# Rescheduling the expert-projection phase: more wide blocks, separate PSUM banks for two blocks at the seam, and shifted modulation, angle and gate positions

A Trainium2 kernel in raw Bass, reviewed for correctness before it was run.

## The reference

~~~python
import jax, jax.numpy as jnp
from jax import lax
import numpy as np
D_MODEL = 1024
BATCH = 1
SEQ = 256
DEPTH = 2
RET_HEADS = 8
RET_DK = 64
RET_DV = D_MODEL // RET_HEADS
RET_CHUNK = 128
RET_ROPE_BASE = 10000.0
ATT_HD = 64
ATT_HEADS = D_MODEL // ATT_HD
ATT_KV_HEADS = 4
WINDOW = 128
ATT_BLOCK = 128
ROPE_DIMS = ATT_HD // 4
ROPE_THETA = 500000.0
PEER_HEADS = 8
PEER_NKEYS = 128
PEER_EXPERTS = PEER_NKEYS * PEER_NKEYS
PEER_QDIM = 256
PEER_TOPK = 16
PEER_CHUNK = 128
EPS = 1e-6
NEG_INF = -1e30
kernel_name = "hybrid_retention_swa_peer_adaln"
def rmsnorm(x, g):
    xf = x.astype(jnp.float32)
    y = xf * lax.rsqrt(jnp.mean(xf * xf, axis=-1, keepdims=True) + EPS)
    return (y * g.astype(jnp.float32)).astype(x.dtype)
def rotary(t, positions, n_rot, base):
    half = n_rot // 2
    inv = jnp.power(base, -jnp.arange(half, dtype=jnp.float32) * (2.0 / n_rot))
    ang = positions.astype(jnp.float32)[..., None] * inv
    cos = jnp.cos(ang)[:, :, None, :].astype(t.dtype)
    sin = jnp.sin(ang)[:, :, None, :].astype(t.dtype)
    t1 = t[..., :half]
    t2 = t[..., half:n_rot]
    rot = jnp.concatenate([t1 * cos - t2 * sin, t2 * cos + t1 * sin], axis=-1)
    if n_rot == t.shape[-1]:
        return rot
    return jnp.concatenate([rot, t[..., n_rot:]], axis=-1)
def retention(q, k, v):
    B, S, H, dk = q.shape
    dv = v.shape[-1]
    C = RET_CHUNK
    N = S // C
    dt = q.dtype
    k = k * (dk ** -0.5)
    qc = q.reshape(B, N, C, H, dk)
    kc = k.reshape(B, N, C, H, dk)
    vc = v.reshape(B, N, C, H, dv)
    log_g = jnp.log(1.0 - jnp.power(2.0, -5.0 - jnp.arange(H, dtype=jnp.float32)))
    idx = jnp.arange(C, dtype=jnp.float32)
    diff = idx[:, None] - idx[None, :]
    decay = jnp.where(diff >= 0, jnp.exp(log_g[:, None, None] * jnp.maximum(diff, 0.0)), 0.0)
    scores = jnp.einsum('bnchd,bnmhd->bnhcm', qc, kc) * decay.astype(dt)
    inner = jnp.einsum('bnhcm,bnmhe->bnche', scores, vc)
    k_w = jnp.exp(log_g[:, None] * (C - 1.0 - idx)[None, :]).astype(dt)
    kv = jnp.einsum('bnmhd,bnmhe,hm->nbhde', kc, vc, k_w)
    chunk_decay = jnp.exp(log_g * C).astype(kv.dtype)[:, None, None]
    def step(state, kv_i):
        return state * chunk_decay + kv_i, state
    _, prev = lax.scan(step, jnp.zeros((B, H, dk, dv), kv.dtype), kv)
    q_w = jnp.exp(log_g[:, None] * (idx + 1.0)[None, :]).astype(dt)
    cross = jnp.einsum('bnchd,nbhde,hc->bnche', qc, prev, q_w)
    return (inner + cross).reshape(B, S, H, dv)
def head_groupnorm(o, g):
    B, S, H, dv = o.shape
    of = o.astype(jnp.float32)
    mu = jnp.mean(of, axis=-1, keepdims=True)
    var = jnp.mean(jnp.square(of - mu), axis=-1, keepdims=True)
    y = ((of - mu) * lax.rsqrt(var + EPS)).reshape(B, S, H * dv)
    return (y * g.astype(jnp.float32)).astype(o.dtype)
def sliding_window_attention(q, k, v, sinks):
    B, S, HQ, Dh = q.shape
    HKV = k.shape[2]
    G = HQ // HKV
    L = ATT_BLOCK
    N = S // L
    qb = (q * (Dh ** -0.5)).reshape(B, N, L, HKV, G, Dh)
    kb = k.reshape(B, N, L, HKV, Dh)
    vb = v.reshape(B, N, L, HKV, Dh)
    def with_prev(t):
        prev = jnp.concatenate([jnp.zeros_like(t[:, :1]), t[:, :-1]], axis=1)
        return jnp.concatenate([prev, t], axis=2)
    kk = with_prev(kb)
    vv = with_prev(vb)
    s = jnp.einsum('bnqhgd,bnkhd->bnhgqk', qb, kk).astype(jnp.float32)
    qi = jnp.arange(L)[:, None]
    ki = jnp.arange(2 * L)[None, :]
    rel = qi + L - ki
    kpos = jnp.arange(N)[:, None, None] * L - L + ki[None]
    valid = (rel >= 0)[None] & (rel < WINDOW)[None] & (kpos >= 0)
    s = jnp.where(valid[None, :, None, None], s, NEG_INF)
    sink = sinks.astype(jnp.float32).reshape(1, 1, HKV, G, 1, 1)
    m = jnp.maximum(jnp.max(s, axis=-1, keepdims=True), sink)
    p = jnp.exp(s - m)
    p = p / (jnp.sum(p, axis=-1, keepdims=True) + jnp.exp(sink - m))
    o = jnp.einsum('bnhgqk,bnkhd->bnqhgd', p.astype(v.dtype), vv)
    return o.reshape(B, S, HQ * Dh)
def token_mixer(h, positions, w_in, ret_gn_g, sinks, w_out):
    B, S, _ = h.shape
    widths = (RET_HEADS * RET_DK, RET_HEADS * RET_DK, RET_HEADS * RET_DV, RET_HEADS * RET_DV,
              ATT_HEADS * ATT_HD, ATT_KV_HEADS * ATT_HD, ATT_KV_HEADS * ATT_HD, D_MODEL, D_MODEL)
    cuts = [int(c) for c in np.cumsum(widths)[:-1]]
    proj = h @ w_in
    rq, rk, rv, rg, aq, ak, av, gate_a, gate_b = jnp.split(proj, cuts, axis=-1)
    rq = rotary(rq.reshape(B, S, RET_HEADS, RET_DK), positions, RET_DK, RET_ROPE_BASE)
    rk = rotary(rk.reshape(B, S, RET_HEADS, RET_DK), positions, RET_DK, RET_ROPE_BASE)
    ro = retention(rq, rk, rv.reshape(B, S, RET_HEADS, RET_DV))
    ya = head_groupnorm(ro, ret_gn_g) * jax.nn.silu(rg)
    aq = rotary(aq.reshape(B, S, ATT_HEADS, ATT_HD), positions, ROPE_DIMS, ROPE_THETA)
    ak = rotary(ak.reshape(B, S, ATT_KV_HEADS, ATT_HD), positions, ROPE_DIMS, ROPE_THETA)
    yb = sliding_window_attention(aq, ak, av.reshape(B, S, ATT_KV_HEADS, ATT_HD), sinks)
    merged = jax.nn.sigmoid(gate_a) * ya + jax.nn.sigmoid(gate_b) * yb
    return merged @ w_out
def peer(h, wq, k1, k2, u, v):
    B, S, D = h.shape
    H, K, half = PEER_HEADS, PEER_TOPK, PEER_QDIM // 2
    q = (h @ wq).reshape(B, S, H, PEER_QDIM)
    s1 = jnp.einsum('bshd,hnd->bshn', q[..., :half], k1).astype(jnp.float32)
    s2 = jnp.einsum('bshd,hnd->bshn', q[..., half:], k2).astype(jnp.float32)
    v1, i1 = lax.top_k(s1, K)
    v2, i2 = lax.top_k(s2, K)
    cand = (v1[..., :, None] + v2[..., None, :]).reshape(B, S, H, K * K)
    cand_idx = (i1[..., :, None] * PEER_NKEYS + i2[..., None, :]).reshape(B, S, H, K * K)
    top_s, pos = lax.top_k(cand, K)
    experts = jnp.take_along_axis(cand_idx, pos, axis=-1)
    gates = jax.nn.softmax(top_s, axis=-1).astype(h.dtype)
    n_chunk = (B * S) // PEER_CHUNK
    hx = h.reshape(n_chunk, PEER_CHUNK, D)
    ex = experts.reshape(n_chunk, PEER_CHUNK, H * K)
    gx = gates.reshape(n_chunk, PEER_CHUNK, H * K)
    def one_chunk(args):
        xc, ec, gc = args
        act = jax.nn.gelu(jnp.einsum('td,tkd->tk', xc, u[ec]), approximate=False)
        return jnp.einsum('tk,tkd->td', act * gc, v[ec])
    y = lax.map(one_chunk, (hx, ex, gx))
    return y.reshape(B, S, D)
def setup_inputs(seed: int = 0) -> dict:
    key = jax.random.key(seed)
    ks = jax.random.split(key, 18)
    D = D_MODEL
    in_w = 2 * RET_HEADS * RET_DK + 2 * RET_HEADS * RET_DV + ATT_HEADS * ATT_HD + 2 * ATT_KV_HEADS * ATT_HD + 2 * D
    nrm = jax.random.normal
    x = nrm(ks[0], (BATCH, SEQ, D), jnp.float32)
    c = nrm(ks[1], (BATCH, D), jnp.float32)
    positions = (jnp.arange(SEQ, dtype=jnp.int32)[None, :]
                 + jax.random.randint(ks[2], (BATCH, 1), 0, 1024, dtype=jnp.int32))
    ada_w = nrm(ks[3], (DEPTH, D, 6 * D), jnp.float32) * (0.2 * D ** -0.5)
    ada_b = nrm(ks[4], (DEPTH, 6 * D), jnp.float32) * 0.1
    norm1_g = 1.0 + 0.05 * nrm(ks[5], (DEPTH, D), jnp.float32)
    norm2_g = 1.0 + 0.05 * nrm(ks[6], (DEPTH, D), jnp.float32)
    w_in = nrm(ks[7], (DEPTH, D, in_w), jnp.float32) * D ** -0.5
    ret_gn_g = 1.0 + 0.05 * nrm(ks[8], (DEPTH, RET_HEADS * RET_DV), jnp.float32)
    sinks = 0.5 * nrm(ks[9], (DEPTH, ATT_HEADS), jnp.float32)
    w_out = nrm(ks[10], (DEPTH, D, D), jnp.float32) * D ** -0.5
    peer_wq = nrm(ks[11], (DEPTH, D, PEER_HEADS * PEER_QDIM), jnp.float32) * D ** -0.5
    peer_k1 = nrm(ks[12], (DEPTH, PEER_HEADS, PEER_NKEYS, PEER_QDIM // 2), jnp.float32) * (PEER_QDIM // 2) ** -0.5
    peer_k2 = nrm(ks[13], (DEPTH, PEER_HEADS, PEER_NKEYS, PEER_QDIM // 2), jnp.float32) * (PEER_QDIM // 2) ** -0.5
    peer_u = nrm(ks[14], (DEPTH, PEER_EXPERTS, D), jnp.float32) * D ** -0.5
    peer_v = nrm(ks[15], (DEPTH, PEER_EXPERTS, D), jnp.float32) * PEER_HEADS ** -0.5
    final_g = 1.0 + 0.05 * nrm(ks[16], (D,), jnp.float32)
    return {"x": x, "c": c, "positions": positions, "ada_w": ada_w, "ada_b": ada_b,
            "norm1_g": norm1_g, "norm2_g": norm2_g, "w_in": w_in, "ret_gn_g": ret_gn_g,
            "sinks": sinks, "w_out": w_out, "peer_wq": peer_wq, "peer_k1": peer_k1,
            "peer_k2": peer_k2, "peer_u": peer_u, "peer_v": peer_v, "final_g": final_g}
def reference(x, c, positions, ada_w, ada_b, norm1_g, norm2_g, w_in, ret_gn_g, sinks, w_out,
              peer_wq, peer_k1, peer_k2, peer_u, peer_v, final_g):
    cond = jax.nn.silu(c)
    for l in range(DEPTH):
        mod = cond @ ada_w[l] + ada_b[l]
        sh1, sc1, g1, sh2, sc2, g2 = jnp.split(mod, 6, axis=-1)
        h = rmsnorm(x, norm1_g[l]) * (1.0 + sc1[:, None]) + sh1[:, None]
        x = x + g1[:, None] * token_mixer(h, positions, w_in[l], ret_gn_g[l], sinks[l], w_out[l])
        h = rmsnorm(x, norm2_g[l]) * (1.0 + sc2[:, None]) + sh2[:, None]
        x = x + g2[:, None] * peer(h, peer_wq[l], peer_k1[l], peer_k2[l], peer_u[l], peer_v[l])
    return rmsnorm(x, final_g)
_drawn_inputs = setup_inputs
def setup_inputs(seed=0):
    import zlib
    import numpy as np
    out = dict(_drawn_inputs(seed))
    spreads = {}
    factors = {'norm1_g': 5.647, 'norm2_g': 5.557, 'ret_gn_g': 8.0, 'sinks': 32.762}
    for name, (base, spread) in spreads.items():
        noise = np.random.default_rng([zlib.crc32(name.encode()), seed]).standard_normal(out[name].shape)
        drawn = base * np.exp(spread * noise) if base else spread * noise
        out[name] = __import__('jax').numpy.asarray(drawn.astype(out[name].dtype))
    for name, factor in factors.items():
        out[name] = (out[name] * factor).astype(out[name].dtype)
    return out
~~~

## The kernel before

This version passed the check below.

Parts that the change does not touch are left out, as marked.

~~~python
from contextlib import ExitStack
import concourse.bass as bass
import concourse.mybir as mybir
import numpy as np
F32 = mybir.dt.float32
F32R = mybir.dt.float32r
F16 = mybir.dt.float16
I32 = mybir.dt.int32
U32 = mybir.dt.uint32
U16 = mybir.dt.uint16
ALU = mybir.AluOpType
ACT = mybir.ActivationFunctionType
AX_X = mybir.AxisListType.X
ds = bass.ds
P = 128
D = 1024
SEQ = 256
DEPTH = 2
EPS = 1e-6
KC = D // P
TB = SEQ // P
RH, RDK, RDV = 8, 64, 128
AH, AKV, AHD = 16, 4, 64
ATT_SCALE = AHD ** -0.5
RSTD_FACTOR = -0.5 / D
LOW_AT = 4
PH, NKEYS, TOPK = 8, 128, 16
UNITS = TB * PH
NARROW = TOPK // 2
N_CAND = TOPK + (TOPK - 1) * NARROW
REMOVED = -3.0e38
C_RQ, C_RK, C_RV, C_AQ, C_AK, C_AV, C_GB, C_GA, C_RG = 0, 4, 8, 16, 24, 26, 28, 36, 44
V_HALF = 512
N_WIN = 52
N_ROT = 9
GA_RAW = 41
N_WOUT, N_WQ, N_U, N_V = KC, 2 * PH, NKEYS, NKEYS
B_WIN = 0
B_WOUT = B_WIN + N_WIN
B_WQ = B_WOUT + N_WOUT
B_U = B_WQ + N_WQ
B_V = B_U + N_U
N_TOKEN = C_AQ - C_RV + C_GB - C_AV
E_WIN = N_WIN - N_TOKEN
E_WQ, E_U, E_ALL = E_WIN, E_WIN + N_WQ, E_WIN + N_WQ + N_U
N_BLOCKS = B_V + N_V
RING = 4
LONG = 16
N_MOD = 6 * KC
SH1, SC1, G1, SH2, SC2, G2 = range(0, N_MOD, KC)
MOD_FIRST = 2 * KC
MOD_GROUP = 4
MOD_WQ = tuple(B_WQ + m for m in (1, 2, 3, 4, 5, 6, 8, 10, 12, 14))
MOD_AT = ((16, 18, 19, 21, 23, 25, 27, 30, 31, 32, 33, 37, 38, 39, 40, 41, 42, 43, 44, 45, 47, 49, 51, 52, 53, 54) + MOD_WQ,
          (5, 7, 9, 11, 12, 13, 14, 16, 18, 19, 21, 23, 25, 27, 29, 30, 31, 32, 42, 43, 47, 49, 51, 52) + MOD_WQ[:8])
ROTATE_AT = ((9, 10, 11, 12), (4, 6, 8, 10))
SWAP_BEHIND = ((12, 12, 14, 15), (5, 7, 9, 11))
RET_AT = (14, 10)
ANGLE_AT = 13
PE_GROUP = 3
MOD_WIN = tuple(len(at) for at in MOD_AT)
MOD_V_AT = ((86, 92, 98, 104, 110, 116) + tuple(N_U + m for m in (4, 10, 60, 119, 120, 124)), ())
MOD_L = (MOD_FIRST, MOD_FIRST + MOD_WIN[0] + len(MOD_V_AT[0]))
assert MOD_L[1] + MOD_WIN[1] + len(MOD_V_AT[1]) == DEPTH * N_MOD
assert MOD_L[1] == N_MOD + 2 * KC and not MOD_WIN[0] % 2
V_COPIES = 5
SWAPS = 4
BATCH = 8
POOL_TOK, ACT_TOK = 3, 4
GATE_SCALE = 1024.0
N_SPARSE = 40
DENSE = SEQ - N_SPARSE
N_GATE = DENSE // BATCH
N_PICK = PH * TOPK
SP_GROUPS = P // N_SPARSE
SP_STEPS = -(-N_PICK // SP_GROUPS)
SP_PICKS = SP_GROUPS * SP_STEPS
SP_ROWS = SP_GROUPS * N_SPARSE
TAIL = slice(P // 2, P)
SP_SLOTS = 4
SPREAD_AT = 19
TOK_AT = 7
DOT_FIRST, MIX_FIRST, SP_SUM_AT = 2, 61, 120
SP_ACT_AT = 60
N_NARROW = 6
W_PJ = 0
W_DS = W_PJ + N_WIN * SEQ
DW = SEQ + P
W_PT0 = W_DS
W_HF = W_DS + RH * DW
W_SQ = W_HF + KC * SEQ
W_JUNK = W_SQ
W_ROT = W_SQ + 1024
W_DECAY = W_SQ + KC * SEQ
W_S0 = W_DECAY
W_PT1 = W_DECAY
W_TRIG = W_DECAY + RH * DW
W_MASK = W_TRIG + 4 * SEQ
W_VTOK = W_MASK + 2 * P
VW = D + AKV * AHD
W_S1 = W_VTOK + TB * VW
assert W_PT1 + AH * 2 * P == W_MASK and W_S1 + AH * 2 * P <= NKEYS * SEQ
W_QT = 0
W_KT = W_DECAY
W_MOD_WQ = W_KT + 2 * PH * NKEYS
assert W_MOD_WQ + 2 * D <= W_MASK
W_SCORE = 28672
assert NKEYS * DENSE <= W_SCORE
UNIT_BLOCKS = 5
Q_FIRST = 7
N_EARLY = N_WQ - Q_FIRST
N_U1 = UNIT_BLOCKS * UNITS - N_EARLY
TURN_AT = N_U1 + 2
G_FIRST = N_U1 + 5
TOK_COPY_AT = N_U1 - 3
M_PROD = N_U1 + 6
N_PROD = N_U - M_PROD
FIRST_U = range(TOK_AT - 1, N_U1)
LATE_U = range(81, 123)
WIDE_U = tuple(FIRST_U) + tuple(LATE_U)
assert G_FIRST < LATE_U[0] and N_U1 % 4 == 3 and LATE_U[0] % 4 == 1 and (LATE_U[-1] + 1) % 4 == 3
EU = (1, 6, 7, 0)
def wide(l, m):
    return l > 0 and (2 <= m < C_RV or C_AQ <= m < C_AV or C_GB <= m < GA_RAW)
def evicted(m):
    if m >= B_WQ:
        return E_WQ + m - B_WQ
    return m - (C_AQ - C_RV) * (m >= C_AQ) - (C_GB - C_AV) * (m >= C_GB)
def score_heads(j):
    h = 8 * (j // 4) + 4 * (j % 2) + 2 * (j // 2 % 2)
    return h, h + 1
def unit_at(i):
    pair, half, one = i // 4, i // 2 % 2, i % 2
    return PH * half + 2 * pair + one, 2 * pair + half
def gate_after(b):
    return G_FIRST + b * 50 // N_GATE
def dot_at(j):
    return DOT_FIRST + 57 * j // (SP_STEPS - 1)
def mix_at(j):
    return MIX_FIRST + 57 * j // (SP_STEPS - 1)
K_ID, K_ONE, K_IOTA = 0, 128, 256
K_FR, K_FA, K_EPS = 384, 385, 386
K_SEL = 388
K_ALL = K_SEL + N_SPARSE
V_N1, V_N2, V_GN, V_FIN = 0, 16, 32, 48
V_ADAB = 56
V_SINK = V_ADAB + DEPTH * N_MOD
V_C = V_SINK + DEPTH * AH
V_ALL = V_C + KC
TWO_PI_1 = 6.28125
TWO_PI_2 = float(np.float32(2 * np.pi - 6.28125))
TWO_PI_3 = float(np.float32(2 * np.pi - 6.28125 - np.float64(np.float32(2 * np.pi - 6.28125))))
MAGIC = 12582912.0
PI_SAFE = 3.1415925
def ge(eng, sem, value):
    if isinstance(value, int) and value <= 0:
        return
# ... lines 158 to 177 left out
def build(nc, x, c, positions, consts, decay, mask, vectors, ada, win, wout, wq, keys, u, v, u_rows, out):
    ctx = ExitStack()
    with ctx:
        def sb(name, shape, dt=F32):
            return ctx.enter_context(nc.sbuf_tensor(name, shape, dt))
        def sem(name):
            return ctx.enter_context(nc.semaphore(name))
# ... lines 185 to 208 left out
        row16 = sb("row16", [P, SEQ], F16)
        neg = sb("neg", [P, N_GATE, ACT_TOK])
        cond_t = sb("cond_t", [P, KC])
        spare = sb("spare", [P, 2 * SP_PICKS + 3 * SP_STEPS])
        number16 = sb("number16", [P, TOPK], F16)
        ps = ctx.enter_context(nc.psum_tensor("ps", [P, 8, 512], F32))
        trig_dram = nc.dram_tensor("trig_scratch", [P, 4 * SEQ], F32, kind="Internal").ap()
# ... lines 216 to 300 left out
        hot1_ready, hot2_pool, hot2_act, hot2_dve, gate_mat, gate_used = map(sem, (
            "hot1_ready", "hot2_pool", "hot2_act", "hot2_dve", "gate_mat", "gate_used"))
        ones_ready, score_used, producted = map(sem, ("ones_ready", "score_used", "producted"))
        phi_ready, plo_ready = map(sem, ("phi_ready", "plo_ready"))
        y_done, y_low, ulow_copied, sq_paired = map(sem, ("y_done", "y_low", "ulow_copied", "sq_paired"))
# ... lines 306 to 311 left out
        EV = E_ALL
        bank = lambda b: ps[:, b, :]
        E, M, Y = (0, 1), (2, 3), (4, 5, 6, 7)
        YC = (1, 0, 2, 3, 4, 5, 6, 7)
        def home(m):
            return (M if m < 2 or C_AQ <= m < C_AQ + 2 else E)[m % 2]
        block = ctx.enter_context(nc.Block())
        @block.sync
        def _(sp):
# ... lines 321 to 331 left out
            def swap(l, g):
                c, half = (2 * g, RDK // 2) if g < 4 else (C_AQ + 2 * (g - 4), AHD // 8)
                ge(sp, rotated, N_ROT * l + g - 1)
                sp.wait_ge(out_taken, l * EV + evicted(c + 1) + 1)
                for at in (0, half, RDK, RDK + half):
                    to = at + half if at % RDK == 0 else at - half
                    sp.dma_start(rot_tmp[to:to + half, g % 2], pj[at:at + half, c:c + 2, :]).then_inc(swap_in[g % 2], 16)
            def mods_first(g, which):
                for a in range(2):
# ... lines 341 to 369 left out
            srcs = [(N_WIN, lambda l, m: win[l, m]), (N_WOUT, lambda l, m: wout[l, m]),
                    (N_WQ, lambda l, m: wq[l, m]), (N_U, lambda l, m: u[l, m]), (N_V, lambda l, m: v[l, m])]
            for l in range(DEPTH):
                base = l * N_BLOCKS
                for q, (count, src) in enumerate(srcs):
                    first = 0
                    def mods_behind(n):
                        for k in range(2, MOD_WIN[l]):
                            if n == MOD_AT[l][k - 2] + 5:
                                mod_load(MOD_L[l] + k, MOD_AT[l][k] >= B_WQ + Q_FIRST)
                    if q == 0:
                        if l:
                            for j in range(RING):
                                load(src, 0, j, base, l)
                            sp.wait_ge(block_done, l * N_BLOCKS)
                            sp.wait_ge(row_used, 2 * SP_STEPS * l)
                            for a in range(2):
                                mod_load(MOD_L[l] + a)
                            sp.wait_ge(trig_out, 16)
                            sp.dma_start(words(W_TRIG, 4 * SEQ), trig_dram).then_inc(trig_in, 16)
                        for m in range(RING if l else KC, N_WIN):
                            if m == (RING if l else KC + 2):
                                sp.dma_start(words(W_DECAY, RH * DW), decay).then_inc(tables_in, 16)
                                sp.dma_start(mask_t, mask).then_inc(tables_in, 16)
                                if l == 0:
                                    for a in range(2):
                                        mod_load(MOD_FIRST + a)
                            load(src, m // RING, m % RING, base, l)
                            mods_behind(m)
                            if l == 0 and m == ANGLE_AT + 7:
                                sp.wait_ge(trig_made, 2)
                                sp.dma_start(trig_dram, words(W_TRIG, 4 * SEQ)).then_inc(trig_out, 16)
                            for g in range(N_ROT):
                                if m == (SWAP_BEHIND[l][g] if g < 4 else C_AQ + 2 * (g - 4) + 5):
                                    swap(l, g)
                        first = N_WIN // RING
                    if q == 1:
                        for k in range(N_WOUT):
                            load(src, k // RING, k % RING, base, l)
                            mods_behind(B_WOUT + k)
                        first = N_WOUT // RING
                    if q == 2:
                        for m in range(N_WQ):
                            load(src, m // RING, m % RING, base, l)
                            mods_behind(B_WQ + m)
                        first = N_WQ // RING
                    def mods_beside(at):
                        for k in range(len(MOD_V_AT[l])):
                            if at == (MOD_V_AT[l][k - 2] + 5 if k > 1 else 4 * SPREAD_AT):
                                mod_load_v(MOD_L[l] + MOD_WIN[l] + k)
                    if q == 4:
                        for m in range(N_V):
                            load(src, m // RING, m % RING, base, l)
                            mods_beside(N_U + m)
                        first = N_V // RING
                    if q == 3:
# ... lines 426 to 433 left out
                        for g in range(SP_GROUPS):
                            sp.dma_start(spread[N_SPARSE * g:N_SPARSE * (g + 1)],
                                         picked[P - N_SPARSE:P, :, SP_STEPS * g:SP_STEPS * (g + 1)]).then_inc(picks_spread, 16)
                        for m in range(RING * SPREAD_AT, N_U):
                            load(src, m // RING, m % RING, base, l)
                            mods_beside(m)
                        first = N_U // RING
                    if first < count // RING:
                        with sp.Fori(first, count // RING) as i:
# ... lines 443 to 453 left out
        def _(pool):
# ... lines 455 to 458 left out
            for l in range(DEPTH):
# ... lines 460 to 464 left out
                def hot(b):
                    if b >= 2:
                        pool.wait_ge(gate_mat, N_GATE * l + b - 1)
                    for t in range(POOL_TOK):
                        col = ds(b * BATCH + t, 1)
                        last = nc.gpsimd.tensor_scalar(hot2[:, b % 2, t, :], iota, rt[:, 1, col], rt[:, 2, col],
                                                       ALU.is_equal, ALU.mult)
                    last.then_inc(hot2_pool, 1)
                for b in range(N_GATE):
                    hot(b)
                pool.wait_ge(picks_spread, 16 * SP_GROUPS * (l + 1))
                pool.wait_ge(gate_mat, N_GATE * (l + 1))
                for j in range(2 * SP_STEPS):
                    if j >= SP_SLOTS:
# ... lines 479 to 486 left out
        def _(act):
# ... lines 488 to 492 left out
            def take(n, dst, func, m):
                act.wait_ge(block_done, n + 1)
                nc.scalar.activation(dst, bank(home(m))[:, 0:SEQ], func).then_inc(out_taken, 1)
            act.wait_ge(c_in, 16)
            nc.scalar.activation(sig, cond[:], ACT.Sigmoid).then_inc(sig_c, 1)
# ... lines 498 to 536 left out
            def take_eight(n, dst):
                act.wait_ge(block_done, n + KC)
                for a in range(KC // 2):
                    nc.scalar.copy(dst[:, 2 * a:2 * a + 2, :], bank(4 + a).rearrange("p (a t) -> p a t", a=2)).then_inc(out_taken, 2)
            for l in range(DEPTH):
                norm(2 * l, SH1, l * N_BLOCKS)
# ... lines 543 to 602 left out
                for m in range(N_WIN):
# ... lines 604 to 614 left out
                    elif not (C_RV <= m < C_AQ or C_AV <= m < C_GB):
                        if wide(l, m - 1):
                            act.wait_ge(out_taken, l * EV + evicted(m))
                        take(n, pj[:, m:m + 1, :], func, m)
                    if l == 0 and m == ANGLE_AT + 3:
                        turn_angles(1)
                    if m in (11, 15):
# ... lines 622 to 647 left out
                    if m in (41, 42):
                        gb = pj[:, C_GB + 4 * (m - 41):C_GB + 4 * (m - 40), :]
                        act.wait_ge(out_taken, l * EV + evicted(GA_RAW))
                        nc.scalar.activation(gb, gb, ACT.Sigmoid).then_inc(gates_in, 1)
                    if m == 43:
# ... lines 653 to 678 left out
                def fill(g):
                    lo, hi = M_PROD + 4 * g, min(M_PROD + 4 * g + 4, N_U)
                    nc.scalar.copy(acts[:, lo:hi, :].rearrange("p m (h t) -> p (m h) t", h=2),
                                   ones[:, 0:DENSE // 2].unsqueeze(1).broadcast_to([P, 2 * (hi - lo), DENSE // 2])
                                   ).then_inc(ones_ready, 1)
                def hot(b):
                    if b >= 2:
                        act.wait_ge(gate_mat, N_GATE * l + b - 1)
                    for t in range(ACT_TOK):
                        o = hot2[:, b % 2, POOL_TOK + t, :]
# ... lines 689 to 698 left out
                def round_pair(m, s):
                    nc.scalar.copy(pair_hi[s][:, 0:2, 0:nd], acts[:, ds(m, 2), 0:nd]).then_inc(phi_ready, 1)
                nd = DENSE
                n_fill = (N_PROD + 3) // 4
                nc.scalar.activation(small[:, 0, 3, 0:1], eps, ACT.Gelu)
                for m in range(N_U):
                    n = l * N_BLOCKS + B_U + m
                    for b in range(N_GATE):
                        if gate_after(b) - 1 == m:
                            if b == 0:
                                act.wait_ge(choices_ready, 2 * (l + 1))
                            hot(b)
                    if m == N_U - 1:
                        act.wait_ge(gate_used, N_GATE * (l + 1))
                        round_pair(0, 0)
                    round_hi(n + 2, (n + 2) % RING)
                    act.wait_ge(block_done, n + 1)
                    if m in WIDE_U:
                        nc.scalar.copy(p_both[:, 1, m % 2, 0:nd], bank(EU[m % 4])[:, nd:2 * nd]).then_inc(ulow_copied, 1)
                    if m - 1 in FIRST_U:
                        nc.scalar.activation(acts[:, m - 1:m, 0:nd], bank(EU[(m - 1) % 4])[:, 0:nd], ACT.Gelu).then_inc(out_taken, 1)
                    if m - 1 in LATE_U:
                        act.wait_ge(producted, l * N_PROD + m - M_PROD - 2)
                        nc.scalar.activation(acted[:, (m - 1) % 2:(m - 1) % 2 + 1, 0:nd], bank(EU[(m - 1) % 4])[:, 0:nd],
                                             ACT.Gelu).then_inc(out_taken, 1)
                    if m < M_PROD:
                        o = acts[:, m:m + 1, 0:nd]
                    else:
                        if m >= M_PROD + 2 and m not in LATE_U:
                            act.wait_ge(producted, l * N_PROD + m - M_PROD - 1)
                        o = acted[:, m % 2:m % 2 + 1, 0:nd]
                    if m not in WIDE_U:
                        nc.scalar.activation(o, bank(E[m % 2])[:, 0:nd], ACT.Gelu).then_inc(out_taken, 1)
                    if m == 2:
                        copy_scores(3)
                    if m in (TOK_COPY_AT, TOK_COPY_AT + 1):
                        half = m - TOK_COPY_AT
                        if half == 0:
                            act.wait_ge(tok_turned, l + 1)
                            act.wait_ge(score_used, l + 1)
                        nc.scalar.copy(h_own[TAIL, 512 * half:512 * (half + 1)], bank(M[half])[TAIL]).then_inc(tok_copied, 1)
                    if 8 <= m < 8 + 4 * n_fill and m % 4 == 0:
                        fill((m - 8) // 4)
                    if m == N_U1 - 1:
                        act.wait_ge(shifted, l + 1)
                        nc.scalar.activation(res[:, 2, :, :], res[:, 2, :, :], ACT.Exp).then_inc(exped, 1)
                def outputs(i, end=False):
                    for j in range(RING):
                        m = RING * i + j
                        n = l * N_BLOCKS + B_V + m
                        if j % 2 == 0 and not (end and j):
                            act.wait_ge(block_done, n)
                            round_pair(m + 2, 1 - j // 2)
                        if not (end and (j == 3 or j == 2 and l == DEPTH - 1)):
                            round_hi(n + 2, (j + 2) % RING)
                act.wait_ge(producted, (l + 1) * N_PROD)
                st.loop(SP_ACT_AT // RING, 0, outputs)
                act.wait_ge(row_used, 2 * SP_STEPS * l + SP_STEPS)
                nc.scalar.activation(dots, dots, ACT.Gelu).then_inc(sp_gelu, 1)
                st.loop(N_V // RING - 1, 0, outputs, first=SP_ACT_AT // RING)
                root_table()
# ... lines 760 to 763 left out
        def _(dve):
# ... lines 765 to 870 left out
            for l in range(DEPTH):
# ... lines 872 to 935 left out
                def merge(g):
                    rg, ga = (pj[:, c + 2 * g:c + 2 * g + 2, :] for c in (C_RG, C_GA))
                    r2, h2 = ro[:, 2 * g:2 * g + 2, :], hf[:, 2 * g:2 * g + 2, :]
                    dve.wait_ge(gates_in, 3 * (l + 1))
                    dve.wait_ge(out_taken, l * EV + evicted(C_RG + 2 * g + 1) + 1)
                    dve.wait_ge(gn_scaled, 4 * l + g + 1)
                    st.link(tt(rg, rg, ga, ALU.mult))
# ... lines 943 to 956 left out
                def add_wide(m):
                    at = [j for j in range(N_WIN) if wide(l, j)].index(m)
                    dve.wait_ge(wide_copied, at + 1)
                    tt(pj[:, m, :], pj[:, m, :], bank(home(m))[:, 0:SEQ], ALU.add).then_inc(out_taken, 1)
                for m in range(N_WIN):
                    n = l * N_BLOCKS + m
# ... lines 963 to 1088 left out
                def hot(b):
                    if b >= 2:
                        dve.wait_ge(gate_mat, N_GATE * l + b - 1)
                    if b == 0:
                        dve.wait_ge(choices_ready, 2 * (l + 1))
# ... lines 1094 to 1101 left out
                def weigh(b, products):
                    if b == 0:
                        dve.wait_ge(ones_ready, (l + 1) * ((N_PROD + 3) // 4))
                        dve.wait_ge(out_taken, l * EV + E_U + M_PROD)
                    else:
                        dve.wait_ge(gate_used, N_GATE * l + b)
                    dve.wait_ge(gate_mat, N_GATE * l + b + 1)
                    if products:
                        dve.wait_ge(producted, l * N_PROD + products)
                    a8 = acts[:, :, b * BATCH:(b + 1) * BATCH].rearrange("p i (h t) -> p i h t", h=2)
                    g8 = ps[:, 2 + 2 * (b % 2):4 + 2 * (b % 2), :].rearrange("p h (t i) -> p i h t", t=BATCH // 2)
                    tt(a8, a8, g8, ALU.mult).then_inc(gate_used, 1)
                def product(m, weighed):
                    dve.wait_ge(out_taken, l * EV + E_U + m + 1)
                    if weighed:
                        dve.wait_ge(gate_used, N_GATE * l + weighed)
                    tt(acts[:, m, 0:nd], acts[:, m, 0:nd], acted[:, m % 2, 0:nd], ALU.mult).then_inc(producted, 1)
                def low_pair(m):
                    s = m // 2 % 2
# ... lines 1121 to 1151 left out
                def mod_beside(at):
                    if at in MOD_V_AT[l]:
                        k = MOD_V_AT[l].index(at)
                        dve.wait_ge(mod_in2[k % 2], 16 * (len(MOD_V_AT[0]) // 2 * l + k // 2 + 1))
                        mod_block(MOD_L[l] + MOD_WIN[l] + k, mod_ring2[:, k % 2, :])
                weighed = products = 0
# ... lines 1158 to 1197 left out
                product(N_U - 1, weighed)
                dve.wait_ge(producted, (l + 1) * N_PROD)
                n0 = l * N_BLOCKS + B_V
                def add_low(p):
# ... lines 1202 to 1232 left out
                for k in range(KC):
# ... lines 1234 to 1237 left out
                    to = xT[:, k, 0:nd]
                    stt(to, bank(YC[k])[:, 0:nd], mod[:, l, G2 + k:G2 + k + 1], to, ALU.mult, ALU.add).then_inc(x_ready, 1)
                if l + 1 < DEPTH:
                    low((l + 1) * N_BLOCKS, 0)
# ... lines 1242 to 1245 left out
        def _(pe):
            mm, turn = nc.tensor.matmul, nc.tensor.transpose
            def project(n, e, j, both=False, nd=SEQ, behind=2, to=None, then=None):
                s = j % 2
                pe.wait_ge(hi_ready, n + 1)
                if e is not None:
                    ge(pe, out_taken, e - behind + 1)
                full = bank(E[s] if to is None else to)
                o = full[:, 0:nd]
                for k in range(KC):
                    w = w_hi[:, s, P * k:P * (k + 1)]
# ... lines 1257 to 1259 left out
                    else:
                        mm(o, w, h_hi[:, k, 0:nd], start=(k == 0), stop=False)
                        mm(o, w, h_lo[:, k, 0:nd], start=False, stop=False)
                pe.wait_ge(lo_ready, n + 1)
                for k in range(KC):
                    last = mm(o, w_lo[:, s, P * k:P * (k + 1)], h_hi[:, k, 0:nd], start=False, stop=(k == KC - 1),
                              skip_group_check=both)
                if then:
# ... lines 1268 to 1296 left out
            def project_pair(q, n, e):
# ... lines 1298 to 1304 left out
                pe.wait_ge(hi_ready, n + 2)
                ge(pe, out_taken, e)
                pe.wait_ge(lo_ready, n + 1)
                for k in range(KC):
# ... lines 1309 to 1325 left out
            def project_wide(l, m, j, after_wide=True, first=FIRST_U[0], halves=0):
                s, n = j % 2, l * N_BLOCKS + B_U + m
                pe.wait_ge(hi_ready, n + 1)
                pe.wait_ge(out_taken, l * EV + E_U + m - 2)
                o = bank(EU[j % 4])
                for k in range(KC):
                    mm(o[:, 0:2 * DENSE].rearrange("p (a t) -> p a t", a=2), w_hi[:, s, P * k:P * (k + 1)], h_both[:, :, k, 0:DENSE],
                       start=(k == 0), stop=False, skip_group_check=True)
                pe.wait_ge(lo_ready, n + 1)
                for k in range(KC):
                    last = mm(o[:, 0:DENSE], w_lo[:, s, P * k:P * (k + 1)], h_hi[:, k, 0:DENSE], start=False, stop=False,
                              skip_group_check=True)
                if after_wide:
                    pe.wait_ge(ulow_copied, l * len(WIDE_U) + halves + m - first)
                    last = add_half(j - 1)
                last.then_inc(block_done, 1)
            def stage_wide(l):
                with pe.Fori(0, (N_U1 - TOK_AT) // LONG) as i:
                    for j in range(LONG):
                        project_wide(l, TOK_AT + LONG * i + j, TOK_AT + j)
            def square_sum(q, k):
                pe.wait_ge(sq_ready, KC * q + k + 1)
                last = mm(bank(E[1])[:, 0:SEQ], ones, sq[:, k, :], start=(k == 0), stop=(k == KC - 1))
                if k == KC - 1:
                    last.then_inc(ssq_ready, 1)
            def square_sums(q):
                for k in (0, 2, 6, 4, 7):
                    if k < 6:
                        pe.wait_ge(sq_paired, 3 * (q - 1) + k // 2 + 1)
                    square_sum(q, k)
            pe.wait_ge(small_in, 16)
            for k in range(KC):
                square_sum(0, k)
            first_scales(PE_GROUP)
            for l in range(DEPTH):
                if l:
                    project_pair(2 * l, l * N_BLOCKS, l * EV)
                else:
                    project_eight()
                def project_v(m):
                    n = l * N_BLOCKS + m
                    s, f, q = m % 2, (m - C_RV) // 4, (m - C_RV) % 4
                    o = [bank(b) for b in (M, E)[f]]
                    def part(t, c, w, h):
                        return mm(o[t], h[:, 2 * q + c, P * t:P * (t + 1)], w[:, s, V_HALF * c:V_HALF * (c + 1)],
                                  start=(q == 0 and c == 0 and w is w_hi and h is h_hi),
                                  stop=(q == 3 and c == 1 and w is w_lo))
                    pe.wait_ge(hi_ready, n + 1)
                    for t in range(TB):
                        if l and q == 0:
                            pe.wait_ge(out_taken, l * EV + (C_RV - 1 if f else 1) + t)
                        for c in range(2):
                            part(t, c, w_hi, h_hi)
# ... lines 1379 to 1436 left out
                def att_score(b, i):
                    w = P * (b + 1)
                    q = TB * l + b
                    if b == 0 and i == 0:
                        pe.wait_ge(rotated, N_ROT * (l + 1))
                        pe.wait_ge(ret_decayed, RH * (l + 1))
                    if b or i:
                        pe.wait_ge(att_masked, 8 * q + 2 * i)
                    for j in range(2):
# ... lines 1446 to 1504 left out
                for k in range(N_WOUT):
# ... lines 1506 to 1531 left out
                    last.then_inc(block_done, 1)
                pe.wait_ge(out_taken, l * EV + E_WIN)
                square_sums(2 * l + 1)
                project_pair(2 * l + 1, l * N_BLOCKS + B_WQ, l * EV + E_WQ)
                def scores(pair):
                    if pair == 0:
                        pe.wait_ge(keys_in, 16 * (l + 1))
                    pe.wait_ge(out_taken, l * EV + E_WQ + 4 * pair + 4)
                    for g in (2 * pair, 2 * pair + 1):
                        if g >= 2:
# ... lines 1542 to 1547 left out
                for m in range(2, N_WQ):
                    project(l * N_BLOCKS + B_WQ + m, l * EV + E_WQ + m if m >= 4 else None, m % RING)
                    if m in (5, 9, 13):
                        scores((m - 5) // 4)
                for m in range(2):
                    project(l * N_BLOCKS + B_U + m, l * EV + E_U + m, m % RING, nd=DENSE)
                scores(3)
                def turn_tokens():
# ... lines 1556 to 1562 left out
                for m in range(2, TOK_AT - 1):
                    project(l * N_BLOCKS + B_U + m, l * EV + E_U + m, m % RING, nd=DENSE)
                project_wide(l, TOK_AT - 1, TOK_AT - 1, after_wide=False)
                turn_tokens()
                stage_wide(l)
                def gate(b):
                    g = N_GATE * l
                    if b >= 2:
                        pe.wait_ge(gate_used, g + b - 1)
                    pe.wait_ge(hot1_ready, g + b + 1)
                    pe.wait_ge(hot2_dve, g + b + 1)
                    pe.wait_ge(hot2_act, g + b + 1)
                    pe.wait_ge(hot2_pool, g + b + 1)
                    for h in range(2):
                        for t in range(BATCH // 2):
                            o = bank(2 + 2 * (b % 2) + h)[:, P * t:P * (t + 1)]
                            k = BATCH // 2 * h + t
                            for c in (1, 0):
                                last = mm(o, hot2h[:, b % 2, k, c, :], hot1h[:, b % 2, k // 2, :, k % 2], start=(c == 1), stop=(c == 0))
                    last.then_inc(gate_mat, 1)
                def last_half():
                    pe.wait_ge(ulow_copied, l * len(WIDE_U) + len(FIRST_U))
                    return add_half(FIRST_U[-1])
                def last_late_half():
                    pe.wait_ge(ulow_copied, (l + 1) * len(WIDE_U))
                    return add_half(LATE_U[-1])
                for m in range(N_U1, N_U):
                    after_first, after_late = m - FIRST_U[-1], m - LATE_U[-1]
                    if m in LATE_U:
                        project_wide(l, m, m, m > LATE_U[0], LATE_U[0], len(FIRST_U))
                    else:
                        project(l * N_BLOCKS + B_U + m, l * EV + E_U + m, m % RING, nd=DENSE,
                                behind=3 if after_first in (1, 2) or after_late in (1, 2) else 2,
                                then=last_half if after_first == 1 else last_late_half if after_late == 1 else None)
                    if m == TURN_AT:
                        pe.wait_ge(gates_ready, l + 1)
                        pe.wait_ge(score_copied, 8 * (l + 1))
                        pe.wait_ge(tok_copied, 2 * (l + 1))
                        for a in range(3):
                            for t in range(TB):
                                o = bank(M[a // 2])[:, SEQ * (a % 2) + P * t:SEQ * (a % 2) + P * (t + 1)]
                                last = turn(o, res[:, a, PH * t:PH * (t + 1), :].rearrange("p a k -> p (a k)"), ident)
                        last.then_inc(choice_turned, 1)
                    for b in range(N_GATE):
                        if gate_after(b) == m:
                            if b == 0:
                                pe.wait_ge(choices_ready, 2 * (l + 1))
                            gate(b)
                nd = DENSE
                def part_y(j, c, which):
                    pp, vv = ((pair_hi, w_hi), (pair_lo, w_hi), (pair_hi, w_lo))[which]
                    return mm(bank(YC[c])[:, 0:nd], vv[:, j % 2, P * c:P * (c + 1)], pp[j // 2][:, j % 2, 0:nd],
                              start=False, stop=False, skip_group_check=True)
                def both_y(j, c, begin):
                    return mm(bank(YC[c])[:, 0:2 * nd].rearrange("p (a t) -> p a t", a=2), w_hi[:, j % 2, P * c:P * (c + 1)],
                              (h_both[:, :, j - 2, 0:nd] if j >= 2 else p_both[:, j, :, 0:nd]), start=begin, stop=False, skip_group_check=True)
                def outputs_y(i, blocks, first=False, last_ones=False):
                    for j in range(blocks):
                        m = RING * i + j
                        n = l * N_BLOCKS + B_V + m
                        begin = first and j == 0
                        pe.wait_ge(hi_ready, n + 1)
                        if j % 2 == 0:
                            pe.wait_ge(plo_ready, l * (N_V // 2) + i * (RING // 2) + j // 2 + 1)
                        p = m - (N_V - N_NARROW) if last_ones else -1
                        if p >= 0:
                            held = (2 * p - 2, 2 * p - 1) if p else ()
                            for which in range(3):
                                if which == 2:
# ... lines 1632 to 1639 left out
                        else:
                            for c in (2, 3, 4, 5, 6, 7, 0, 1):
                                if begin and c == 0:
                                    pe.wait_ge(out_taken, l * EV + E_U + N_U)
                                both_y(j, c, begin)
                            pe.wait_ge(lo_ready, n + 1)
# ... lines 1646 to 1648 left out
                def sum_mixed():
                    pe.wait_ge(row_used, 2 * SP_STEPS * (l + 1))
                    for c in range(KC):
                        mm(bank(YC[c])[:, 2 * nd:2 * nd + N_SPARSE], mixed[:, P * c:P * (c + 1)], sel[0:SP_ROWS], start=False, stop=False,
                           skip_group_check=True)
                outputs_y(0, RING, first=True)
# ... lines 1655 to 1669 left out
def constants():
# ... lines 1671 to 1681 left out
    con[:SP_ROWS, K_SEL:K_SEL + N_SPARSE] = np.tile(np.eye(N_SPARSE), (SP_GROUPS, 1))
# ... lines 1683 to 1690 left out
def kernel(x, c, positions, ada_w, ada_b, norm1_g, norm2_g, w_in, ret_gn_g, sinks, w_out,
# ... lines 1692 to 1741 left out
    for name, a in ins.items():
        a = np.ascontiguousarray(a)
        arrays[f"in_{name}"] = a
        args.append(nc.dram_tensor(f"in_{name}", a.shape, mybir.dt.from_np(a.dtype), kind="ExternalInput").ap())
    out = nc.dram_tensor("out", (P, KC, SEQ), F32, kind="ExternalOutput").ap()
# ... lines 1747 to 1751 left out
~~~

## The change

The change tightens the schedule around the expert projection. It starts the late wide blocks at 77 instead of 81. It gives two of the narrow blocks between the wide runs PSUM banks of their own, so that TensorE can run up to four blocks ahead of ScalarE there. It also spreads the modulation blocks over quieter positions, computes the angles earlier, and packs the gate matmuls slightly closer.

~~~diff
--- before.py
+++ after.py
@@ -50,17 +50,17 @@
 SH1, SC1, G1, SH2, SC2, G2 = range(0, N_MOD, KC)
 MOD_FIRST = 2 * KC
 MOD_GROUP = 4
 MOD_WQ = tuple(B_WQ + m for m in (1, 2, 3, 4, 5, 6, 8, 10, 12, 14))
-MOD_AT = ((16, 18, 19, 21, 23, 25, 27, 30, 31, 32, 33, 37, 38, 39, 40, 41, 42, 43, 44, 45, 47, 49, 51, 52, 53, 54) + MOD_WQ,
+MOD_AT = ((16, 18, 19, 21, 23, 25, 27, 28, 30, 31, 32, 33, 37, 38, 39, 40, 41, 42, 43, 44, 45, 47, 49, 51, 52, 53) + MOD_WQ,
           (5, 7, 9, 11, 12, 13, 14, 16, 18, 19, 21, 23, 25, 27, 29, 30, 31, 32, 42, 43, 47, 49, 51, 52) + MOD_WQ[:8])
 ROTATE_AT = ((9, 10, 11, 12), (4, 6, 8, 10))
 SWAP_BEHIND = ((12, 12, 14, 15), (5, 7, 9, 11))
 RET_AT = (14, 10)
-ANGLE_AT = 13
+ANGLE_AT = 8
 PE_GROUP = 3
 MOD_WIN = tuple(len(at) for at in MOD_AT)
-MOD_V_AT = ((86, 92, 98, 104, 110, 116) + tuple(N_U + m for m in (4, 10, 60, 119, 120, 124)), ())
+MOD_V_AT = ((84, 88, 92, 96, 100, 104, 108, 112, 116) + tuple(N_U + m for m in (4, 31, 60)), ())
 MOD_L = (MOD_FIRST, MOD_FIRST + MOD_WIN[0] + len(MOD_V_AT[0]))
 assert MOD_L[1] + MOD_WIN[1] + len(MOD_V_AT[1]) == DEPTH * N_MOD
 assert MOD_L[1] == N_MOD + 2 * KC and not MOD_WIN[0] % 2
 V_COPIES = 5
@@ -115,10 +115,11 @@
 TOK_COPY_AT = N_U1 - 3
 M_PROD = N_U1 + 6
 N_PROD = N_U - M_PROD
 FIRST_U = range(TOK_AT - 1, N_U1)
-LATE_U = range(81, 123)
+LATE_U = range(77, 123)
 WIDE_U = tuple(FIRST_U) + tuple(LATE_U)
+SEAM_BANK = {N_U1 + 2: 2, N_U1 + 3: 3}
 assert G_FIRST < LATE_U[0] and N_U1 % 4 == 3 and LATE_U[0] % 4 == 1 and (LATE_U[-1] + 1) % 4 == 3
 EU = (1, 6, 7, 0)
 def wide(l, m):
     return l > 0 and (2 <= m < C_RV or C_AQ <= m < C_AV or C_GB <= m < GA_RAW)
@@ -132,9 +133,9 @@
 def unit_at(i):
     pair, half, one = i // 4, i // 2 % 2, i % 2
     return PH * half + 2 * pair + one, 2 * pair + half
 def gate_after(b):
-    return G_FIRST + b * 50 // N_GATE
+    return G_FIRST + b * 49 // N_GATE
 def dot_at(j):
     return DOT_FIRST + 57 * j // (SP_STEPS - 1)
 def mix_at(j):
     return MIX_FIRST + 57 * j // (SP_STEPS - 1)
@@ -395,9 +396,9 @@
                                     for a in range(2):
                                         mod_load(MOD_FIRST + a)
                             load(src, m // RING, m % RING, base, l)
                             mods_behind(m)
-                            if l == 0 and m == ANGLE_AT + 7:
+                            if l == 0 and m == ANGLE_AT + 12:
                                 sp.wait_ge(trig_made, 2)
                                 sp.dma_start(trig_dram, words(W_TRIG, 4 * SEQ)).then_inc(trig_out, 16)
                             for g in range(N_ROT):
                                 if m == (SWAP_BEHIND[l][g] if g < 4 else C_AQ + 2 * (g - 4) + 5):
@@ -717,9 +718,10 @@
                         nc.scalar.copy(p_both[:, 1, m % 2, 0:nd], bank(EU[m % 4])[:, nd:2 * nd]).then_inc(ulow_copied, 1)
                     if m - 1 in FIRST_U:
                         nc.scalar.activation(acts[:, m - 1:m, 0:nd], bank(EU[(m - 1) % 4])[:, 0:nd], ACT.Gelu).then_inc(out_taken, 1)
                     if m - 1 in LATE_U:
-                        act.wait_ge(producted, l * N_PROD + m - M_PROD - 2)
+                        if m > M_PROD + 2:
+                            act.wait_ge(producted, l * N_PROD + m - M_PROD - 2)
                         nc.scalar.activation(acted[:, (m - 1) % 2:(m - 1) % 2 + 1, 0:nd], bank(EU[(m - 1) % 4])[:, 0:nd],
                                              ACT.Gelu).then_inc(out_taken, 1)
                     if m < M_PROD:
                         o = acts[:, m:m + 1, 0:nd]
@@ -727,9 +729,9 @@
                         if m >= M_PROD + 2 and m not in LATE_U:
                             act.wait_ge(producted, l * N_PROD + m - M_PROD - 1)
                         o = acted[:, m % 2:m % 2 + 1, 0:nd]
                     if m not in WIDE_U:
-                        nc.scalar.activation(o, bank(E[m % 2])[:, 0:nd], ACT.Gelu).then_inc(out_taken, 1)
+                        nc.scalar.activation(o, bank(SEAM_BANK.get(m, E[m % 2]))[:, 0:nd], ACT.Gelu).then_inc(out_taken, 1)
                     if m == 2:
                         copy_scores(3)
                     if m in (TOK_COPY_AT, TOK_COPY_AT + 1):
                         half = m - TOK_COPY_AT
@@ -1348,9 +1350,9 @@
                 last = mm(bank(E[1])[:, 0:SEQ], ones, sq[:, k, :], start=(k == 0), stop=(k == KC - 1))
                 if k == KC - 1:
                     last.then_inc(ssq_ready, 1)
             def square_sums(q):
-                for k in (0, 2, 6, 4, 7):
+                for k in (0, 2, 4, 6, 7):
                     if k < 6:
                         pe.wait_ge(sq_paired, 3 * (q - 1) + k // 2 + 1)
                     square_sum(q, k)
             pe.wait_ge(small_in, 16)
@@ -1591,9 +1593,10 @@
                     if m in LATE_U:
                         project_wide(l, m, m, m > LATE_U[0], LATE_U[0], len(FIRST_U))
                     else:
                         project(l * N_BLOCKS + B_U + m, l * EV + E_U + m, m % RING, nd=DENSE,
-                                behind=3 if after_first in (1, 2) or after_late in (1, 2) else 2,
+                                behind=3 if after_first in (1, 2) or after_late in (1, 2) else 4 if after_first in (3, 4, 5, 6) else 2,
+                                to=SEAM_BANK.get(m),
                                 then=last_half if after_first == 1 else last_late_half if after_late == 1 else None)
                     if m == TURN_AT:
                         pe.wait_ge(gates_ready, l + 1)
                         pe.wait_ge(score_copied, 8 * (l + 1))
@@ -1606,8 +1609,9 @@
                     for b in range(N_GATE):
                         if gate_after(b) == m:
                             if b == 0:
                                 pe.wait_ge(choices_ready, 2 * (l + 1))
+                                pe.wait_ge(out_taken, l * EV + E_U + N_U1 + 4)
                             gate(b)
                 nd = DENSE
                 def part_y(j, c, which):
                     pp, vv = ((pair_hi, w_hi), (pair_lo, w_hi), (pair_hi, w_lo))[which]
~~~

## The check

The check is the build for the chip, then a run in the instruction-level simulator with its race detector on. The run must end, and the outputs must be finite and agree with the reference within bounds. The ways it can end:

A. it passes
B. a data race: two accesses to the same memory (SBUF, PSUM or DRAM) that nothing orders, a PSUM bank conflict among them
C. a semaphore race: a wait that different increments can meet, or an increment or clear that is not ordered with a wait and can change what the wait sees
D. deadlock or hang: instructions wait on each other for ever, whether the build finds the cycle, the simulator stops, or the run times out
E. NaN or inf turns up in an output or on the way
F. wrong values: finite, but they differ from the reference by more than the check allows
G. a read of memory that was never written or still holds another tile's data, or an access out of bounds
H. the build refuses the kernel: no space, an operand or instruction that the hardware rules do not allow, or a check of the builder such as low-precision accumulation
I. the chip stops the program with an error

## The review, before the run

Constants: `N_U1` = 5·16 − 9 = 71, `TURN_AT` = 73, `G_FIRST` = 76, `M_PROD` = 77, `N_PROD` = 51. `FIRST_U` is 6..70, the new `LATE_U` is 77..122, and `SEAM_BANK` is {73: 2, 74: 3}. The asserts hold: 76 < 77, 71 % 4 = 3, 77 % 4 = 1, 123 % 4 = 3.

**Least trusted place: PSUM banks 2 and 3 at blocks 73 and 74.** These are the `M` banks. At `m == TURN_AT`, which is 73, PE transposes the choices into `bank(M[a // 2])`. For a = 0, 1 that fills bank 2 columns 0:512; for a = 2 it fills bank 3 columns 0:256.

- Block 73 now goes to bank 2 columns 0:216. The turn follows it directly in PE's stream and rewrites those columns.
- ScalarE reads block 73 with `bank(SEAM_BANK.get(m, E[m % 2]))[:, 0:nd]` once `block_done` arrives.
- The waits before the turn are `gates_ready`, `score_copied` and `tok_copied`. Their visible ScalarE feeders are the `Exp` at m = 70, the score copies and the token copies at m = 68, 69. None implies that the Gelu of 73 has run; a wait on `out_taken` ≥ E_U + 74 would be needed.
- Block 74 goes to bank 3 straight after the turn. Its `behind=4` gives a wait for E_U + 71, and it also waits for `hi_ready`, which ScalarE raises. Neither says that the transposed choices in bank 3 have been copied out.
- PE waits for `choices_ready` only at gate 0, behind block 76. So block 74's write and the copy after `choice_turned` are unordered, on the same bank and the same columns.
- The new wait `E_U + N_U1 + 4` (blocks 0..74 taken) protects blocks 73 and 74 from gate 0, but comes after both overlaps.

Before the change these blocks sat in banks 1 and 0, so the turn had banks 2 and 3 to itself. The Trainium skill's PSUM page says that two engines on one bank and quadrant must be kept apart by semaphore, so this is both a race and a bank conflict. The values would also go wrong: block 73 could read transposed choices, and the choice data could be replaced by projection sums.

**Other banks at the seam.**
- 71 (bank 1) waits for blocks through 68, the last user of bank 1. 72 (bank 0) waits through 69; 67 used bank 0.
- 75 (bank 1) waits for E_U + 72, so block 71 is taken. 76 (bank 0) waits for E_U + 73, so block 72 is taken.
- 77 and 78 use banks 6 and 7, last held by 69 and 70. 79 and 80 use banks 0 and 1, and their waits cover 76 and 75. Safe.
- The token copies out of banks 2 and 3 precede the Gelu of 69 in ScalarE's order, so block 73 does not collide with them.

**`acted` slots.** The Gelu of 77 and 78 needs no earlier product. At m = 80 the wait is for 1 product, which frees slot 1 for block 79. `if m > M_PROD + 2` skips only values −1 and 0. For l = 1 the previous layer's products were awaited before its output phase. Safe.

**Modulation counts.** `MOD_AT[0]` still has 26 + 10 = 36 entries and `MOD_V_AT[0]` has 9 + 3 = 12. `MOD_L[1]` = 64, and 64 + 24 + 8 = 96. In the second ring each refill trails the use of its slot by 5 blocks, for example entry 9 loads at 117 and is used at 132. Safe.

**Square sums.** Reordering to 0, 2, 4, 6, 7 keeps start on 0 and stop on 7, and all waits are monotone. Safe.

**Angles.** The store to `trig_dram` stays at block 20 (8 + 12) and still waits for `trig_made`. The temporaries of the earlier angle work are not shown, which leaves a small doubt.

**Gates.** The last gate is 76 + 26·49 // 27 = 123, inside the loop. Block 74 needs no gate, so the new wait cannot deadlock.

Chances: A 4%, B 87%, C 1%, D 2%, E 1%, F 4%, G 0.5%, H 0.4%, I 0.1%.

Forecast: B.

## The result

The version failed with a data race.

~~~text
PsumBankConflict: PSUM bank conflict (core 0): Activation READ(ps) and the earlier PE WRITE(ps) both use PSUM bank 2, partitions 0-31, and nothing orders them: the earlier instruction is PE instruction #3314 and engine Activation is only synchronized with PE instructions through #3310. Two engines may not access one 2048-byte PSUM bank within the same 32-partition quadrant at the same time, reads included and whether or not their bytes overlap (here partitions 0-127 on PE and 0-127 on Activation): the bank is one single-ported RAM per partition and the hardware does not arbitrate. On trn2 the NEFF runs to completion and NRT reports TRAINIUM_NC_ERROR_TYPE_PSUM_COLLISION (NRT_EXEC_COMPLETED_WITH_ERR, code 1004), a colliding read can return corrupted data and a colliding Activation or DVE write is mostly dropped; measured for every pairing of a PE write, an Activation read or write and a DVE read or write in one block, clean across quadrants and across banks. Order the two with a semaphore wait, or put them on different banks. (neuron-cc's scheduler fences such pairs, in a pass concourse does not run; Tile serializes the accesses to each PSUM bank.)
Prior Instruction I-14506 :  PE Matmult out=[dt.float32@ps_set+1408:[[4096, 128], [1, 128]]] in=[dt.float32@con_set:[[428, 128], [1, 128]], dt.float32@hot1_set+384:[[2048, 128], [1, 128]]] start_tensor_calc=True stop_tensor_calc=True is_transpose=True tile_size=(128, 128) tile_position=(0, 0) 
Current Instruction I-3479 : ACT Activation wait:S[block_done]>=150 out=[dt.float32@big_set+15768:[[32768, 128], [1, 216]]] in=[dt.float32@ps_set+1024:[[4096, 128], [1, 216]], 0, 1, 0] func=ActivationFunctionType.Gelu  update:S[out_taken]++1
~~~

## The repair

A later version passed the same check. Against the failing version:

~~~diff
--- before.py
+++ after.py
@@ -112,19 +112,19 @@
 N_U1 = UNIT_BLOCKS * UNITS - N_EARLY
 TURN_AT = N_U1 + 2
 G_FIRST = N_U1 + 5
 TOK_COPY_AT = N_U1 - 3
 M_PROD = N_U1 + 6
 N_PROD = N_U - M_PROD
 FIRST_U = range(TOK_AT - 1, N_U1)
 LATE_U = range(77, 123)
 WIDE_U = tuple(FIRST_U) + tuple(LATE_U)
-SEAM_BANK = {N_U1 + 2: 2, N_U1 + 3: 3}
+SEAM_BANK = {N_U1 + 2: 4, N_U1 + 3: 5}
 assert G_FIRST < LATE_U[0] and N_U1 % 4 == 3 and LATE_U[0] % 4 == 1 and (LATE_U[-1] + 1) % 4 == 3
 EU = (1, 6, 7, 0)
 def wide(l, m):
     return l > 0 and (2 <= m < C_RV or C_AQ <= m < C_AV or C_GB <= m < GA_RAW)
 def evicted(m):
     if m >= B_WQ:
         return E_WQ + m - B_WQ
     return m - (C_AQ - C_RV) * (m >= C_AQ) - (C_GB - C_AV) * (m >= C_GB)
 def score_heads(j):
~~~

## Why

The fault is `SEAM_BANK = {N_U1 + 2: 2, N_U1 + 3: 3}` meeting the transposes at `TURN_AT = N_U1 + 2`. `N_U1` is 71, so block 73 accumulates in bank 2. In the same trip of PE's loop, right after `project`, the branch `if m == TURN_AT` transposes the choices into `bank(M[a // 2])`, and `M = (2, 3)`.

The message fits this by count.

- The Activation waits for `block_done` ≥ 150. `B_U` is 52 + 8 + 16 = 76, so in layer 0 block 73 has n = 149, and ScalarE waits for n + 1 = 150.
- Its output offset 15768 is 73 · 216, the row of `acts` for block 73.
- Its input `ps_set+1024` is the start of bank 2, at 512 floats per bank.
- The PE instruction is a transpose to `ps_set+1408`, which is bank 2, column 384. `SEQ * (a % 2) + P * t` gives 384 at a = 1, t = 1, the fourth and last transpose into bank 2.
- ScalarE is synchronized through PE #3310, and the conflict is with #3314. If #3310 is the matmul that raises `block_done` for block 73, the fourth transpose after it is #3314.

In code order, PE finishes block 73, raises `block_done`, waits for `gates_ready`, `score_copied` and `tok_copied`, and then transposes. ScalarE wakes on `block_done` and reads bank 2. Nothing visible before the turn waits for the `out_taken` of block 73: block 73's own wait, with `behind=4`, reaches only E_U + 70. The added wait for `E_U + N_U1 + 4` stands at gate 0, behind block 76, which is too late.

The reported pair touches disjoint columns. The first transpose, to columns 0:128, can overwrite bytes that ScalarE still has to read, so a true overwrite is possible as well as a bank conflict.

The repair changes one line, to `SEAM_BANK = {N_U1 + 2: 4, N_U1 + 3: 5}`. PE and ScalarE both take the bank from this table, so both sides move together. The turn keeps banks 2 and 3 to itself, and the wide blocks use banks 1, 6, 7 and 0. The next visible writer of banks 4 and 5 is gate 1, since `gate` uses `2 + 2 * (b % 2) + h`. Gate 1 comes after gate 0 in PE's stream, and gate 0 has already waited until blocks 0 to 74 were taken. The wait that was too late for banks 2 and 3 is therefore early enough for gate 1's reuse of banks 4 and 5. This is a cure: the conflict is removed, not hidden.

The repair keeps the new modulation positions, `ANGLE_AT`, the order of the square sums, the start of `LATE_U` and the gate spacing. The passing run shows that they did not have to be undone.

Block 74 in bank 3 looks open to a second overlap with the transposed choices, but the run stopped at bank 2 and the code that copies the choices out is left out. Some earlier uses of banks 4 and 5 are also left out, so their safety rests on the passing run.

## On a chip

Yes, it can do harm. The Trainium skill's PSUM page says that hardware does not arbitrate a bank and quadrant that two engines access at the same time: such a run ends with status 1004 and colliding reads mostly return wrong data. By the code, even without a simultaneous access, one of the first two transposes, if it wins the race, replaces columns of block 73 before the Gelu reads them; this was not run on a chip.

## The review in hindsight

The forecast was B, and the review named the pair that the tool reported: the transposes at block 73 and ScalarE's Gelu of block 73, both in bank 2. The step that decided it was to evaluate `SEAM_BANK` and `TURN_AT` to the same block number and place the turn directly behind `project` in PE's stream. It then asked of each wait before the turn whether it implied that block 73 had been read, and found none that did.

It also saw that the new wait at gate 0 "comes after both overlaps". The second overlap, block 74 in bank 3, was not reported and remains an inference. The repaired version keeps the waits and banks of blocks 71, 72 and 75 to 80, which the review closed as safe, and passes; the point about the token copies and block 73 no longer arises there. No real flaw appears in the argument.

## What to carry to other kernels

When a block is moved to another PSUM bank, list every writer and reader of the new bank between the block's matmuls and its evacuation, including one-off work such as transposes in the same loop trip. An engine's own program order does not protect a reader on another engine: the next writer of that bank needs a wait ahead of it that implies that the evacuation has run. A wait that covers the evacuation does nothing for a reuse of the bank that stands before it in the writer's stream. By the skill's PSUM page, disjoint columns of one bank and quadrant are no protection.
